# A change to a kernel

A Trainium2 kernel in Tile. Each change is traced through the code before it is run; then its result is given, and at the end why.

## The inputs

From the reference program:

~~~python
D_MODEL = 1024
BATCH = 1
SEQ = 1024
DEPTH = 1
GRID_W = 64
CTX_LEN = 256
N_DIR = 2
RET_HEADS = 4
RET_DK = 128
RET_DV = 128
RET_WIDTH = RET_HEADS * RET_DV
RET_CHUNK = 128
RWKV_HEADS = 8
RWKV_N = 64
RWKV_WIDTH = RWKV_HEADS * RWKV_N
DECAY_LORA = 32
AAA_LORA = 32
GATE_LORA = 96
D_FF = 2816
N_MOD = 9
ROPE_BASE = 10000.0
NORM_EPS = 1e-6
RET_GN_EPS = 1e-5
RWKV_GN_EPS = 64e-5
IN_SPLITS = (RET_WIDTH, 2 * RET_WIDTH, 3 * RET_WIDTH, 4 * RET_WIDTH,
             4 * RET_WIDTH + RWKV_WIDTH, 4 * RET_WIDTH + 2 * RWKV_WIDTH, 4 * RET_WIDTH + 3 * RWKV_WIDTH,
             4 * RET_WIDTH + 3 * RWKV_WIDTH + D_MODEL)
IN_WIDTH = 4 * RET_WIDTH + 3 * RWKV_WIDTH + 2 * D_MODEL
kernel_name = 'hybrid_retention_rwkv7_macaron_dit'
_first_inputs = setup_inputs
_narrow_inputs = setup_inputs
~~~

The reference program's inputs, by name, type and shape:

~~~text
x: float32 [1, 1024, 1024]
c: float32 [1, 1024]
ctx: float32 [1, 256, 1024]
c_ctx: float32 [1024]
w_mod: float32 [1, 1024, 9216]
b_mod: float32 [1, 9216]
g_ffn1: float32 [1, 1024]
ffn1_w_gate: float32 [1, 1024, 2816]
ffn1_w_up: float32 [1, 1024, 2816]
ffn1_w_down: float32 [1, 2816, 1024]
g_mix: float32 [1, 1024]
w_in: float32 [1, 1024, 5632]
ret_decay_logit: float32 [1, 2, 4]
w_ret_o: float32 [1, 512, 1024]
rwkv_mu_rkv: float32 [1, 3, 512]
rwkv_mu_x: float32 [1, 3, 1024]
rwkv_w0: float32 [1, 2, 512]
rwkv_w1: float32 [1, 2, 1024, 32]
rwkv_w2: float32 [1, 2, 32, 512]
rwkv_a0: float32 [1, 2, 512]
rwkv_a1: float32 [1, 2, 1024, 32]
rwkv_a2: float32 [1, 2, 32, 512]
rwkv_g1: float32 [1, 1024, 96]
rwkv_g2: float32 [1, 96, 512]
rwkv_k_k: float32 [1, 512]
rwkv_k_a: float32 [1, 512]
rwkv_r_k: float32 [1, 8, 64]
rwkv_ln_w: float32 [1, 512]
rwkv_ln_b: float32 [1, 512]
w_rwkv_o: float32 [1, 512, 1024]
w_out: float32 [1, 1024, 1024]
g_ffn2: float32 [1, 1024]
ffn2_w_gate: float32 [1, 1024, 2816]
ffn2_w_up: float32 [1, 1024, 2816]
ffn2_w_down: float32 [1, 2816, 1024]
g_final: float32 [1024]
~~~

## The kernel

This version passes the check below. Parts that the changes do not touch are left out, as marked.

~~~python
import math
from contextlib import ExitStack
import numpy as np
import concourse.bass as bass
import concourse.tile as tile
from concourse import mybir
from concourse.masks import make_identity
from concourse._compat import with_exitstack
F32 = mybir.dt.float32
F32R = mybir.dt.float32r
AF = mybir.ActivationFunctionType
ALU = mybir.AluOpType
PSUM = bass.MemoryType.PSUM
P = 128
D = 1024
KT = 8
TL = 1024
TC = 256
T = TL + TC
# ... lines 20 to 23 left out
class Kern:
# ... lines 25 to 38 left out
    def wpools(self, ctx, nraw, nsplit, parts=1, **k):
        self.wraw = ctx.enter_context(self.tc.tile_pool(name="wraw", bufs=nraw, **k))
        self.wspl = ctx.enter_context(self.tc.tile_pool(name="wspl", bufs=nsplit, **k))
        self.parts = parts
    def unit(self, src, shape=1):
        nc = self.nc
        hi = self.wspl.tile([P, 1024], F32R, tag="whi", name="whi")
        lo = self.wspl.tile([P, 1024], F32R, tag="wlo", name="wlo")
        n, k = 1024 // self.parts, shape // self.parts
        for i in range(self.parts):
            raw = self.wraw.tile([P, n], F32, tag="wraw", name="wraw")
            if shape == 1:
                nc.sync.dma_start(out=raw, in_=src)
            else:
                nc.sync.dma_start(out=raw.rearrange("p (k c) -> p k c", k=k), in_=src[:, i * k:(i + 1) * k])
            s = slice(i * n, (i + 1) * n)
            nc.scalar.activation(hi[:, s], raw, AF.Copy)
            nc.gpsimd.tensor_tensor(out=lo[:, s], in0=raw, in1=hi[:, s].bitcast(F32), op=ALU.subtract)
        return hi, lo
    def cols(self, w, c0):
        return self.unit(w[:, c0:c0 + P].rearrange("(k p) c -> p k c", p=P), KT)
    def mm3(self, ps, w, ws, x, xs, start, stop, full=None):
        mm = self.nc.tensor.matmul
        xs = (full, xs) if full else xs
        mm(ps, w[0][:, ws], x[0][xs], start=start, stop=False)
        mm(ps, w[0][:, ws], x[1][xs], start=False, stop=False)
        mm(ps, w[1][:, ws], x[0][xs], start=False, stop=stop)
# ... lines 66 to 86 left out
        ps = pp.tile([P, 512], F32, tag="nps", name="nps")
# ... lines 88 to 93 left out
    def modulate(self, h, u, c0, n, rb, sc, sh, pool, nt=4):
        nc = self.nc
        for k in range(KT):
            t = pool.tile([P, 512], F32, tag="nt", name="nt", bufs=nt)[:, :n]
            nc.vector.scalar_tensor_tensor(out=t, in0=h[:, k, c0:c0 + n], scalar=sc[:, k:k + 1], in1=rb, op0=ALU.mult, op1=ALU.mult)
            hi, lo = u[0][:, k, :n], u[1][:, k, :n]
# ... lines 100 to 111 left out
        for nm, n in names:
# ... lines 113 to 117 left out
        ps = pp.tile([P, 512], F32, tag="tp", name="vps")
# ... lines 119 to 122 left out
        for nm, n in names:
# ... lines 124 to 127 left out
        ps = [pm.tile([P, 512], F32, tag="modr%d" % j, name="modr%d" % j) for j in range(2)]
# ... lines 129 to 166 left out
                st["ps"] = pp.tile([P, 512], F32, tag=tag, name="modps")
# ... lines 168 to 190 left out
    def ffn(self, ctx, u, h, groups, wg, wu, wd, gates, G, extra=(), done=None, cut=512, **where):
        nc, tc = self.nc, self.tc
        hp = ctx.enter_context(tc.tile_pool(name="hid", bufs=G + 1, **where))
# ... lines 194 to 198 left out
        def hidden(g_, u_, grp):
# ... lines 200 to 209 left out
            hl = hp.tile([P, n], F32R, tag="hl%d" % c0, name="hl")
            nc.vector.tensor_tensor(out=hl, in0=s, in1=hh.bitcast(F32), op=ALU.subtract)
            return hh, hl
        def down(fs, grp, o=0, w=None):
            c0, n, v = grp
            w = w or n
            for m in range(KT):
                ps = pd.tile([P, 512], F32, tag="psd", name="psd")[:, :w]
                for i, (wd_, hid) in enumerate(fs):
                    self.mm3(ps, wd_, slice(m * P, (m + 1) * P), hid, slice(o, o + w), i == 0, i == len(fs) - 1, full=slice(None))
                hs = h[:, m, c0 + o:c0 + o + w]
                nc.vector.scalar_tensor_tensor(out=hs, in0=ps, scalar=gates()[v][:, m:m + 1], in1=hs, op0=ALU.mult, op1=ALU.add)
        cols = lambda f: (self.cols(wg, f * P), self.cols(wu, f * P))
        rows = lambda f: self.unit(wd[f * P:(f + 1) * P, :])
        pend, ready = [], None
        for f in range(NF - G):
            g_, u_ = cols(f)
            hid = [hidden(g_, u_, grp) for grp in groups]
# ... lines 228 to 230 left out
            if ready:
                for gi, grp in enumerate(groups):
                    down([(d, x[gi]) for d, x in ready], grp)
                ready = None
            pend.append((d_, hid))
# ... lines 236 to 248 left out
        for gi, grp in enumerate(groups):
            hid = []
            for j, (g_, u_) in enumerate(gu):
                hid.append(hidden(g_, u_, grp))
                if ready and j == 0:
                    for i, x in enumerate(groups):
# ... lines 255 to 260 left out
            todo.append((grp, list(zip(ds, hid))))
        finish(*todo.pop())
    def start(self, ctx, h, u):
        nc, tc, a = self.nc, self.tc, self.a
        sp = ctx.enter_context(tc.tile_pool(name="s0", bufs=2, side="right"))
        sm = ctx.enter_context(tc.tile_pool(name="s0w", bufs=1))
        pp = ctx.enter_context(tc.tile_pool(name="s0p", bufs=2, space=PSUM, side="right"))
        pm = ctx.enter_context(tc.tile_pool(name="s0m", bufs=1, space=PSUM))
        self.columns([("c", 8), ("c_ctx", 8)], sp, pp, nc.scalar, "vecc")
        self.cs = self.keep.tile([P, KT, 2], F32, tag="cs", name="cs")
# ... lines 271 to 273 left out
        def tokens(c0, j):
            tb = c0 // P + j
            xt = sp.tile([P, D], F32, tag="xt", name="xt")
            src = a["x"][0, tb * P:(tb + 1) * P, :] if tb < 8 else a["ctx"][0, (tb - 8) * P:(tb - 7) * P, :]
# ... lines 278 to 280 left out
            for half in range(2):
# ... lines 282 to 288 left out
                else:
                    nc.scalar.activation(to, of, AF.Copy)
# ... lines 291 to 299 left out
        for c0, n, v in GROUPS:
# ... lines 301 to 306 left out
    def ffn1(self, ctx, h, u, done):
        nc, tc, a = self.nc, self.tc, self.a
        gates, now = [], []
        sx = ctx.enter_context(ExitStack())
        def pools(name, bufs):
            now[:] = [sx.enter_context(tc.tile_pool(name=name, bufs=bufs, side="right")), sx.enter_context(tc.tile_pool(name=name + "p", bufs=1, space=PSUM, side="right"))]
        def swap():
            sx.close()
            pools("n2", 1)
        pools("modp", 3)
        def gate1():
            for p in self.mod_dve(2, 2, *now, "mps"):
                p()
            for v in range(2):
                g = self.keep.tile([P, 8], F32, tag="g1_%d" % v, name="g1_%d" % v)
                nc.vector.tensor_scalar(out=g, in0=self.mods[2][v], scalar1=0.5, scalar2=None, op0=ALU.mult)
                gates.append(g)
        side = [gate1]
        for ch in range(3, 9):
            side += self.mod_dve(ch, 2 if ch < 5 else 1, *now, "mps")
        side.append(swap)
# ... lines 328 to 333 stand in the diff
class Mixer:
    def __init__(self, K, cst):
        self.K, self.nc, self.tc, self.a, self.cst = K, K.nc, K.tc, K.a, cst
        self.dram = {}
    def scratch(self, ctx):
        pool = ctx.enter_context(self.tc.tile_pool(name="dram", bufs=1, space=bass.MemoryType.DRAM))
        for nm, shape in (("h", [P, KT, TL]), ("r", [4, P, TL]), ("k", [4, P, T]), ("v", [4, P, T]), ("kk", [4, P, T]), ("wa", [P, T]),
                          ("g", [4, P, TL]), ("q", [4, P, TL]), ("rk", [4, P, T]), ("rv", [4, P, T]), ("sg", [4, P, TL]),
                          ("gret", [KT, P, TL]), ("grw", [KT, P, TL]), ("ro", [4, P, TL]), ):
            self.dram[nm] = pool.tile(shape, F32, tag=nm, name="d_" + nm)
        for i in range(2):
            self.dram["u", i] = pool.tile([P, KT, T], F32, tag="u%d" % i, name="d_u%d" % i)
        for p in range(8):
            for nm, shape in (("bv", [4, P, P]), ("y", [P, 512]), ("rw", [4, P, P])):
                self.dram[nm, p] = pool.tile(shape, F32, tag=nm + str(p), name="d_" + nm + str(p))
    def split(self, hi, lo, src, eng=None):
        nc = self.nc
        nc.scalar.activation(hi, src, AF.Copy)
        (eng or nc.vector).tensor_tensor(out=lo, in0=src, in1=hi.bitcast(F32), op=ALU.subtract)
    def zero_pads(self, pad):
        nc = self.nc
        nc.gpsimd.memset(pad[:, 0:1], 0.0)
        nc.gpsimd.memset(pad[:, TL + 1:TL + 3], 0.0)
        nc.gpsimd.memset(pad[:, PADW - 1:PADW], 0.0)
    def lora(self, u, pool, pp, pk):
        nc, K, a = self.nc, self.K, self.a
        late = []
        mx = K.vec["rwkv_mu_x"]
        for part in range(2):
            ncol = P if part == 0 else 96
            groups = ALL if part == 0 else LAT
            raw = pool.tile([P, KT, P], F32, tag="lraw", name="lraw", bufs=1)[:, :, :ncol]
            if part == 0:
                for z in range(2):
                    for i, nm in enumerate(("rwkv_w1", "rwkv_a1")):
                        c0 = i * 64 + z * 32
                        nc.sync.dma_start(out=raw[:, :, c0:c0 + 32], in_=a[nm][0, z].rearrange("(k p) c -> p k c", p=P))
# ... lines 371 to 373 left out
            wb = pool.tile([P, KT, P], F32, tag="lwb", name="lwb", bufs=1)[:, :, :ncol]
            for k in range(KT):
# ... lines 376 to 378 left out
            wa = pool.tile([P, KT, P], F32, tag="lwa", name="lwa", bufs=1)[:, :, :ncol]
            nc.vector.scalar_tensor_tensor(out=wa, in0=wb, scalar=-2.0, in1=raw, op0=ALU.mult, op1=ALU.add)
            sp = []
            for w, nm in ((wa, "a"), (wb, "b")):
                hi = K.wspl.tile([P, KT, P], F32R, tag="whi", name="lhi")[:, :, :ncol]
                lo = K.wspl.tile([P, KT, P], F32R, tag="wlo", name="llo")[:, :, :ncol]
                self.split(hi, lo, w, nc.gpsimd)
                sp.append((hi, lo))
            def pr(ps, w, c0, n):
                for k in range(KT):
                    us = (slice(None), k, slice(0, n))
                    nc.tensor.matmul(ps, w[0][:, k], u[c0][0][us], start=k == 0, stop=False)
                    nc.tensor.matmul(ps, w[0][:, k], u[c0][1][us], start=False, stop=False)
                    nc.tensor.matmul(ps, w[1][:, k], u[c0][0][us], start=False, stop=k == KT - 1)
            pad = pool.tile([P, PADW], F32, tag="pad", name="lpad")[:ncol]
            self.zero_pads(pad)
            for c0, n in groups:
                ps = pp.tile([P, 512], F32, tag="mm", name="lps")[:ncol, :n]
                pr(ps, sp[1], c0, n)
                nc.scalar.activation(pad[:, pcol(c0):pcol(c0) + n], ps, AF.Copy)
            if part:
                g2 = pool.tile([P, 512], F32, tag="lt", name="g2")[:96]
                nc.sync.dma_start(out=g2, in_=a["rwkv_g2"][0])
                g2h, g2l = (pool.tile([P, 512], F32R, tag="g2" + s, name="g2" + s, bufs=1)[:96] for s in "hl")
                self.split(g2h, g2l, g2)
            for c0, n in groups:
                ps = pp.tile([P, 512], F32, tag="mm", name="lps")[:ncol, :n]
# ... lines 406 to 408 left out
                nc.vector.tensor_tensor(out=t, in0=pad[:, q0 - 1:q0 - 1 + n], in1=pad[:, q0 + 1:q0 + 1 + n], op=ALU.add)
                nc.vector.tensor_tensor(out=t, in0=t, in1=ps, op=ALU.add)
                if part == 0:
                    nc.scalar.activation(t[:64], t[:64], AF.Tanh)
                    nc.sync.dma_start(out=self.dram["wa"][:, c0:c0 + n], in_=t)
                    continue
                nc.scalar.activation(t, t, AF.Sigmoid)
                th, tl = (pool.tile([P, 512], F32R, tag="lg" + s, name="lg" + s)[:96] for s in "hl")
                self.split(th, tl, t)
                def out(c0=c0, n=n, th=th, tl=tl):
                    for hp in range(4):
                        ps = pk.tile([P, 512], F32, tag="kk", name="gps")
                        hs = slice(hp * P, (hp + 1) * P)
                        for j, (x, y) in enumerate(((g2h, th), (g2h, tl), (g2l, th))):
                            nc.tensor.matmul(ps, x[:, hs], y, start=j == 0, stop=j == 2)
                        o = pool.tile([P, 512], F32, tag="lo", name="lo")
                        nc.scalar.activation(o, ps, AF.Copy)
                        nc.sync.dma_start(out=self.dram["g"][hp, :, c0:c0 + n], in_=o)
                late.append(out)
        return late
    def rkv(self, u, pool, pp, pk):
        nc, K, a = self.nc, self.K, self.a
        mu = K.vec["rwkv_mu_rkv"]
        om = K.keep.tile([P, 12], F32, tag="om", name="om")
        nc.vector.tensor_scalar(out=om, in0=mu, scalar1=-1.0, scalar2=1.0, op0=ALU.mult, op1=ALU.add)
# ... lines 434 to 436 left out
        def heads(j, nm):
            for hp in range(4):
                groups = LAT if j == 0 else ALL
# ... lines 440 to 442 left out
                for c0, n in groups:
                    ps = pp.tile([P, 512], F32, tag="mm", name="rps")[:, :n]
                    K.proj(ps, w, u[c0], n)
                    nc.scalar.activation(pad[:, pcol(c0):pcol(c0) + n], ps, AF.Copy)
                s = pool.tile([P, T], F32, tag="rs", name="rs", bufs=3)
                c = j * 4 + hp
                for t0, n in ((0, TL), (TL, TC))[:1 if j == 0 else 2]:
                    o = pcol(t0)
                    sv, pv = s[:, t0:t0 + n], pad[:, o:o + n]
                    nc.vector.tensor_tensor(out=sv, in0=pad[:, o - 1:o - 1 + n], in1=pad[:, o + 1:o + 1 + n], op=ALU.add)
                    nc.scalar.activation(pv, pv, AF.Copy, scale=om[:, c:c + 1])
                    nc.vector.scalar_tensor_tensor(out=sv, in0=sv, scalar=hm[:, c:c + 1], in1=pv, op0=ALU.mult, op1=ALU.add)
                    nc.sync.dma_start(out=self.dram[nm][hp, :, t0:t0 + n], in_=sv)
                if late:
                    late.pop(0)()
                if j == 1:
                    late.append(lambda hp=hp, s=s: self.unit_keys(hp, s, pool, pk))
# ... lines 460 to 465 left out
    def unit_keys(self, hp, k, pool, pp):
        nc, K = self.nc, self.K
        kc = K.vec["rwkv_k_k"][:, hp:hp + 1]
        for c0, n in ALL:
            ks = k[:, c0:c0 + n]
            sq, x, y = (pool.tile([P, 512], F32, tag="kk%d" % i, name="kk%d" % i, bufs=1)[:, :n] for i in range(3))
            nc.scalar.activation(sq, ks, AF.Square, scale=kc)
# ... lines 473 to 479 left out
            nc.vector.tensor_scalar(out=x, in0=x, scalar1=-0.5, scalar2=1.5, op0=ALU.mult, op1=ALU.add)
            nc.vector.tensor_tensor(out=y, in0=y, in1=x, op=ALU.mult)
            nc.vector.scalar_tensor_tensor(out=y, in0=ks, scalar=kc, in1=y, op0=ALU.mult, op1=ALU.mult)
            nc.sync.dma_start(out=self.dram["kk"][hp, :, c0:c0 + n], in_=y)
    def groups(self, which, u, here=False):
        for c0, n in which:
            for k in range(KT):
                for i in range(2):
                    if not here:
                        self.nc.sync.dma_start(out=u[i][:, k, :n].bitcast(F32), in_=self.dram["u", i][:, k, c0:c0 + n])
            yield c0, n, u
            here = False
    def block(self, u, n, col, pp):
        ps = pp.tile([P, 512], F32, tag="f", name="fps")[:, :n]
        self.K.proj(ps, self.K.cols(self.a["w_in"][0], col), u, n)
# ... lines 495 to 501 stand in the diff
                for k in ("cos", "sin"):
                    cs[k] = pool.tile([P, 512], F32, tag=k, name=k, bufs=1)
                    nc.sync.dma_start(out=cs[k], in_=a["cst_" + k][:, c0:c0 + n])
            for hd in range(4):
                for i, nm in enumerate(("q", "rk", "rv", "sg")):
                    if i in (0, 3) and not lat:
                        continue
                    ps = self.block(u, n, 512 * i + hd * P, pp)
                    t = pool.tile([P, 512], F32, tag="gs", name="gs")[:, :n]
                    if i == 3:
                        nc.scalar.activation(t, ps, AF.Tanh, scale=0.5)
                        nc.vector.scalar_tensor_tensor(out=t, in0=t, scalar=1.0, in1=ps, op0=ALU.add, op1=ALU.mult)
                    else:
                        nc.scalar.activation(t, ps, AF.Copy)
                    if i < 2 and lat:
                        sw = pool.tile([P, 512], F32, tag="rsw", name="rsw", bufs=1)
                        for b in range(0, P, 64):
                            nc.sync.dma_start(out=sw[b:b + 32], in_=t[b + 32:b + 64])
                            nc.sync.dma_start(out=sw[b + 32:b + 64], in_=t[b:b + 32])
                        nc.gpsimd.tensor_tensor(out=sw, in0=sw, in1=cs["sin"], op=ALU.mult)
                        nc.vector.tensor_tensor(out=t, in0=t, in1=cs["cos"], op=ALU.mult)
# ... lines 523 to 529 stand in the diff
                    g = pool.tile([P, 512], F32, tag="gs", name="gs")
                    self.nc.scalar.activation(g, ps, AF.Tanh, scale=0.5)
                    self.nc.sync.dma_start(out=self.dram[nm][m, :, c0:c0 + n], in_=g)
def host_consts():
    f = np.float32
    t = np.arange(TL)
    inv = (f(10000.0) ** (-np.arange(32, dtype=f) / f(32))).astype(f)
    cos, sin = np.empty((P, TL), f), np.empty((P, TL), f)
    for b, pos in ((0, t // 64), (64, t % 64)):
        ang = (pos.astype(f)[None, :] * inv[:, None]).astype(f)
        c, s = np.cos(ang).astype(f), np.sin(ang).astype(f)
        cos[b:b + 32] = cos[b + 32:b + 64] = c
# ... lines 542 to 551 left out
    for z in range(2):
        ta, tr = (t if z == 0 else 63 - t), t
        ja, jr = (j if z == 0 else 63 - j), j
        for e in range(2):
            A, R = slice(ab(e), ab(e) + 64), slice(64 - ab(e), 128 - ab(e))
# ... lines 557 to 565 left out
class Rwkv(Mixer):
    def consts_b(self, keep):
        nc, K, a, cst = self.nc, self.K, self.a, self.cst
# ... lines 569 to 574 left out
        nc.vector.tensor_scalar(out=self.ka2[:, 4:8], in0=v["rwkv_k_a"], scalar1=-1.0, scalar2=1.0, op0=ALU.mult, op1=ALU.add)
# ... lines 576 to 589 left out
    def prep(self, s, z, ring, tmp, pp):
        nc, K = self.nc, self.K
        TT = nc.vector.tensor_tensor
        p = PAIRS[z][s]
        lat, t0 = p < 8, p * P
        v4 = lambda x: x.rearrange("p h (c t) -> p h c t", t=C)
        wat = tmp.tile([P, P], F32, tag="wat", name="wat")
        nc.sync.dma_start(out=wat, in_=self.dram["wa"][:, t0:t0 + P])
        d = {}
        for nm in ("r", "k", "v", "kk")[0 if lat else 1:]:
            d[nm] = tmp.tile([P, 4, P], F32, tag="in_" + nm, name="in_" + nm)
            nc.sync.dma_start(out=d[nm], in_=self.dram[nm][:, :, t0:t0 + P].rearrange("h p t -> p h t"))
        w = tmp.tile([P, 8, 65], F32, tag="w", name="w", bufs=2)
        wi = tmp.tile([P, 8, 65], F32, tag="wi", name="wi", bufs=2)
        ta = tmp.tile([P, 4, P], F32, tag="ta", name="ta", bufs=2)
        m = tmp.tile([P, 4, P], F32, tag="m", name="m", bufs=2)
        pad, o = (0, 1) if z == 0 else (64, 0)
        for i in range(2):
            ps = pp.tile([P, 4, P], F32, tag="mm", name="l2ps")
            rs = slice(64 * i + 32 * z, 64 * i + 32 * z + 32)
            for hp in range(4):
                nc.tensor.matmul(ps[:, hp], self.w2[rs, hp * P:(hp + 1) * P], wat[rs], start=True, stop=True, tile_position=(rs.start, 0))
            for hp in range(4):
                b = self.hw0[:, 8 * i + 4 * z + hp:8 * i + 4 * z + hp + 1]
                nc.scalar.activation((ta if i else m)[:, hp], ps[:, hp], AF.Tanh, scale=0.5, bias=b)
        nc.scalar.activation(ta, ta, AF.Identity, scale=-0.5, bias=self.cc[:, 2:3])
# ... lines 616 to 618 left out
        for x, sgn in ((w, 0), (wi, 1)):
            nc.gpsimd.memset(x[:, :, pad:pad + 1], 0.0)
            nc.scalar.activation(x[:, :, o:o + C], th, AF.Exp, scale=(0.5 if sgn else -0.5) * CE, bias=self.cc[:, sgn:sgn + 1])
            x = rev(x.rearrange("p c t -> p (c t)"))
            nc.vector.tensor_tensor_scan(x, x, one, 0.0, op0=ALU.mult, op1=ALU.add)
# ... lines 624 to 626 left out
        bk = tmp.tile([P, 4, 4, C], F32, tag="bk", name="bk")
# ... lines 628 to 634 left out
        for hp in range(4):
            nc.scalar.activation(m[:, hp], ta[:, hp], AF.Identity, scale=self.ka2[:, hp:hp + 1], bias=self.ka2[:, 4 + hp:5 + hp])
# ... lines 637 to 644 left out
            pss = [pp.tile([P, 2, 2, P], F32, tag="mm", name="gps") for h in range(2)]
# ... lines 646 to 662 left out
            ps = pp.tile([P, 4, P], F32, tag="mm", name="bops")
# ... lines 664 to 670 left out
            ps = pp.tile([P, 2, 2, P], F32, tag="mm", name="btps")
# ... lines 672 to 676 left out
        ps = pp.tile([P, 4, P], F32, tag="mm", name="vtps")
# ... lines 678 to 707 left out
    def join(self, g, tmp, pq):
        nc, K = self.nc, self.K
        tt = tmp.tile([P, 8, 32], F32, tag="tt", name="tt")
        for e in range(2):
            of, os = ab(e), ab(e) + 32
            rf, rs = slice(of, of + 32), slice(os, os + 32)
# ... lines 714 to 721 left out
            for q in range(8):
                nc.tensor.matmul(psx[rf, q], tt[rs, q], gb(rs, q, rs), start=True, stop=True, tile_position=(os, of))
            nc.vector.tensor_copy(out=g[rf, e, :, :, rs].rearrange("p a b t -> p (a b) t"), in_=psx[rf])
    def chain(self, un, z, y, first, last, tmp, ps_):
        nc = self.nc
        p, ar, g, bt, wv, pc = (un[k] for k in ("p", "ar", "g", "bt", "wv", "pc"))
        mm = nc.tensor.matmul
        hc = [slice(64 * h, 64 * h + 64) for h in range(2)]
# ... lines 730 to 732 left out
        for e in (0, 1) if z == 0 else (1, 0):
            A, R = slice(ab(e), ab(e) + 64), slice(64 - ab(e), 128 - ab(e))
            q = ps_.tile([P, 4, P], F32, tag="q", name="q")
            qr, ac = (slice(0, P), slice(0, P)) if lat else (A, A)
            for hp in range(4):
                mm(q[qr, hp], ar[:, hp, e, ac], S[:, hp], start=hp == 0, stop=False)
            for hp, h in every:
                mm(q[A, hp, hc[h]], g[R, e, hp, h, A], wv[R, hp, e, hc[h]], start=False, stop=(hp, h) == (3, 1))
            qa = tmp.tile([P, 4, P], F32, tag="qa", name="qa")
            nc.scalar.activation(qa[A], q[A], AF.Copy)
            us = ps_.tile([P, 4, P], F32, tag="us", name="u")
            for hp, h in every:
                mm(us[A, hp, hc[h]], g[A, e, hp, h, A], qa[A, hp, hc[h]], start=True, stop=True)
            nc.scalar.activation(wv[A, :, e], us[A], AF.Copy)
            if not (last and e == 1 - z):
                st = us.rearrange("p h v -> p (h v)")[:, :256].rearrange("p (h v) -> p h v", h=4)
                for hp, h in every:
                    mm(st[hc[h], hp], bt[:, hp, e, hc[h]], wv[:, hp, e, hc[h]], start=True, stop=True)
                for h in range(2):
                    nc.gpsimd.tensor_tensor(out=S[hc[h], :, hc[h]], in0=S[hc[h], :, hc[h]], in1=pc[hc[h], e::2].unsqueeze(2).to_broadcast([64, 4, 64]), op=ALU.mult)
                for h in range(2):
                    nc.vector.tensor_tensor(out=S[hc[h], :, hc[h]], in0=S[hc[h], :, hc[h]], in1=st[hc[h]], op=ALU.add)
            if lat:
                for hp, h in every:
                    mm(q[R, hp, hc[h]], g[:, e, hp, h, R], wv[:, hp, e, hc[h]], start=False, stop=(hp, h) == (3, 1))
                if first:
                    nc.scalar.activation(y[R], f4(q[R]), AF.Copy)
                else:
                    nc.vector.tensor_tensor(out=y[R], in0=y[R], in1=f4(q[R]), op=ALU.add)
            yield
    def readout(self, p, y, tmp, pp):
        nc, K = self.nc, self.K
        t0 = p * P
        b3 = [P, 8, 64]
        y3 = y.rearrange("p (h v) -> p h v", v=64)
        mu = tmp.tile([P, 8], F32, tag="ymu", name="ymu")
        nc.vector.tensor_reduce(out=mu, in_=y3, axis=mybir.AxisListType.X, op=ALU.add)
        nc.vector.tensor_scalar(out=mu, in0=mu, scalar1=1.0 / 64, scalar2=None, op0=ALU.mult)
        nc.vector.tensor_tensor(out=y3, in0=y3, in1=mu.unsqueeze(2).to_broadcast(b3), op=ALU.subtract)
        sq = tmp.tile(b3, F32, tag="ysq", name="ysq", bufs=1)
        nc.scalar.activation(sq, y3, AF.Square)
        var = tmp.tile([P, 8], F32, tag="yvar", name="yvar")
        nc.vector.tensor_reduce(out=var, in_=sq, axis=mybir.AxisListType.X, op=ALU.add)
        nc.vector.tensor_scalar(out=var, in0=var, scalar1=1.0 / 64, scalar2=64e-5, op0=ALU.mult, op1=ALU.add)
        rs = K.rsqrt(tmp, var, 8, "yr")
        nc.vector.tensor_tensor(out=y3, in0=y3, in1=rs.unsqueeze(2).to_broadcast(b3), op=ALU.mult)
        ps = pp.tile([P, 4, P], F32, tag="us", name="ytps")
# ... lines 780 to 782 left out
        for hp in range(4):
            nc.vector.tensor_scalar(out=o[:, hp], in0=ps[:, hp], scalar1=K.vec["rwkv_ln_w"][:, hp:hp + 1], scalar2=K.vec["rwkv_ln_b"][:, hp:hp + 1], op0=ALU.mult, op1=ALU.add)
        x = y.rearrange("p (h t) -> p h t", h=4)
        for src, op in ((self.dram["bv", p], ALU.add), (self.dram["g"][:, :, t0:t0 + P], ALU.mult)):
            nc.sync.dma_start(out=x, in_=src.rearrange("h p t -> p h t"))
            nc.gpsimd.tensor_tensor(out=o, in0=o, in1=x, op=op)
        nc.sync.dma_start(out=self.dram["rw", p].rearrange("h p t -> p h t"), in_=o)
    def recurrences(self, ctx):
        nc, tc = self.nc, self.tc
        pool = lambda nm, bufs, **k: ctx.enter_context(tc.tile_pool(name=nm, bufs=bufs, **k))
        tmp, ring, ct = pool("btmp", 1), pool("bring", 4), pool("bct", 2)
        self.scr = pool("bscr", 2, space=bass.MemoryType.DRAM)
        pp, pc = (pool(nm, 2, space=PSUM) for nm in ("bpp", "bpc"))
        items = [(s, z) for s in range(10) for z in range(2)]
        un, seen = {}, set()
        def ready(i):
            s, z = items[i]
            un[i] = self.prep(s, z, ring, tmp, pp)
            self.inverse(un[i]["g"], nc.vector, tmp)
# ... lines 802 to 804 left out
        for s in range(10):
            old, ys, late, runs = late, [], [], []
            for z in range(2):
                u = un[2 * s + z]
                p, y = u["p"], None
                if p < 8:
                    y = ct.tile([P, 512], F32, tag="y", name="y", bufs=3)
                    if p in seen:
                        nc.sync.dma_start(out=y, in_=self.dram["y", p])
                    ys.append((p, y))
                runs.append(self.chain(u, z, y, p not in seen, s == 9, ct, pc))
                self.join(u["g"], tmp, pc)
                next(runs[z])
            for p, y in old:
                self.readout(p, y, ct, pc)
            for x in runs:
                next(x)
            for p, y in ys:
                if p in seen:
                    late.append((p, y))
                else:
                    nc.sync.dma_start(out=self.dram["y", p], in_=y)
                    seen.add(p)
            for i in (2 * s + 3, 2 * s + 4):
                if i < 20:
# ... lines 830 to 853 stand in the diff
        nc.scalar.dma_start(out=x, in_=a["ret_decay_logit"][0].rearrange("z h -> (z h)").unsqueeze(0).to_broadcast([P, 8]))
        t = [pool.tile([P, 8], F32, tag="gt%d" % i, name="gt%d" % i) for i in range(5)]
        nc.vector.scalar_tensor_tensor(out=t[0], in0=x, scalar=-1.0, in1=x, op0=ALU.mult, op1=ALU.min)
        nc.scalar.activation(t[0], t[0], AF.Exp)
        nc.vector.tensor_scalar(out=t[1], in0=t[0], scalar1=1.0, scalar2=None, op0=ALU.add)
        nc.scalar.activation(t[2], t[1], AF.Ln)
        nc.vector.tensor_scalar(out=t[1], in0=t[1], scalar1=-1.0, scalar2=None, op0=ALU.add)
        nc.vector.tensor_scalar(out=t[3], in0=t[1], scalar1=0.0, scalar2=None, op0=ALU.is_equal)
        nc.vector.tensor_tensor(out=t[2], in0=t[2], in1=t[3], op=ALU.add)
        nc.vector.tensor_tensor(out=t[1], in0=t[1], in1=t[3], op=ALU.add)
        nc.vector.reciprocal(out=t[4], in_=t[1])
        nc.vector.tensor_tensor(out=t[2], in0=t[2], in1=t[4], op=ALU.mult)
        nc.vector.tensor_tensor(out=t[2], in0=t[2], in1=t[0], op=ALU.mult)
        lg = keep.tile([P, 8], F32, tag="lg", name="lg")
        nc.vector.scalar_tensor_tensor(out=lg, in0=x, scalar=0.0, in1=t[2], op0=ALU.min, op1=ALU.subtract)
        self.dchunk = keep.tile([P, 8], F32, tag="dchunk", name="dchunk")
        nc.scalar.activation(self.dchunk, lg, AF.Exp, scale=128.0)
        ks = 128 ** -0.5
        cst = {}
        for k in ("idx", "dqe", "dif", "tri"):
            cst[k] = pool.tile(list(a["cst_" + k].shape), F32, tag="c_" + k, name="c_" + k)
            nc.scalar.dma_start(out=cst[k], in_=a["cst_" + k])
        self.dk = keep.tile([P, 8], F32, tag="dk", name="dk")
        for z in range(2):
            nc.scalar.activation(self.dk[:, 4 * z:4 * z + 4], lg[:, 4 * z:4 * z + 4], AF.Exp, scale=cst["idx"][:, z:z + 1])
        nc.vector.tensor_scalar(out=self.dk, in0=self.dk, scalar1=ks, scalar2=None, op0=ALU.mult)
        self.dq, self.gm = [], []
        for hd in range(4):
            row = []
            for z in range(2):
                d = keep.tile([P, P], F32, tag="dq%d_%d" % (z, hd), name="dq%d_%d" % (z, hd))
                nc.scalar.activation(d, cst["dqe"][:, z], AF.Exp, scale=lg[:, 4 * z + hd:4 * z + hd + 1])
# ... lines 886 to 892 stand in the diff
            nc.vector.tensor_tensor(out=m, in0=m, in1=m2, op=ALU.add)
            self.gm.append(m)
    def retention(self, hd, pool, pp):
        nc, K = self.nc, self.K
        four = lambda nm: pp.tile([P, 4, P], F32, tag="f", name=nm)
        q = pool.tile([P, TL], F32, tag="rq", name="rq")
        k = pool.tile([P, T], F32, tag="rk", name="rk")
        vt = pool.tile([P, 10, P], F32, tag="rkt", name="rvt", bufs=2)
        sg = pool.tile([P, TL], F32, tag="rsg", name="rsg")
        nc.sync.dma_start(out=vt, in_=self.dram["rv"][hd].rearrange("p (b t) -> p b t", t=P))
        for x, nm in ((k, "rk"), (q, "q"), (sg, "sg")):
            nc.sync.dma_start(out=x, in_=self.dram[nm][hd])
        blocks = [(b0, min(4, 10 - b0)) for b0 in range(0, 10, 4)]
        vh = pool.tile([P, 10, P], F32, tag="rv", name="rv")
        for b0, nb in blocks:
# ... lines 908 to 910 left out
            nc.scalar.activation(vh[:, b0:b0 + nb], ps[:, :nb], AF.Copy)
        kt = [pool.tile([P, 10, P], F32, tag="rkt", name="rkt", bufs=2) for z in range(2)]
        for b0, nb in blocks:
# ... lines 914 to 916 left out
            for z in range(2):
                nc.scalar.activation(kt[z][:, b0:b0 + nb], ps[:, :nb], AF.Copy, scale=self.dk[:, 4 * z + hd:4 * z + hd + 1])
        st = [pool.tile([P, 8, P], F32, tag="rst%d" % z, name="rst%d" % z) for z in range(2)]
        for z, seq in enumerate(([8, 9] + list(range(7)), [9, 8] + list(range(7, 0, -1)))):
            cur = None
            for s0 in range(0, 9, 4):
                ps = four("stps")
                for j, c in enumerate(seq[s0:s0 + 4]):
                    nc.tensor.matmul(ps[:, j], kt[z][:, c], vh[:, c], start=True, stop=True)
                for j in range(min(4, 9 - s0)):
                    s = s0 + j
# ... lines 928 to 930 left out
                    else:
                        dst = st[z][:, (s - 1) if z == 0 else (8 - s)]
                        nc.vector.scalar_tensor_tensor(out=dst, in0=cur, scalar=self.dchunk[:, 4 * z + hd:4 * z + hd + 1], in1=ps[:, j], op0=ALU.mult, op1=ALU.add)
# ... lines 934 to 936 left out
        for c0 in (0, 4):
# ... lines 938 to 942 left out
            nc.vector.tensor_tensor(out=pm, in0=ps, in1=self.gm[hd].unsqueeze(1).to_broadcast([P, 4, P]), op=ALU.mult)
            qd = [pool.tile([P, 4, P], F32, tag="rqd%d" % z, name="rqd") for z in range(2)]
            for z, eng in ((0, nc.vector), (1, nc.gpsimd)):
                eng.tensor_tensor(out=qd[z], in0=q4, in1=self.dq[hd][z].unsqueeze(1).to_broadcast([P, 4, P]), op=ALU.mult)
# ... lines 947 to 951 left out
            nc.scalar.activation(yt[:, c0:c0 + 4], py, AF.Copy)
# ... lines 953 to 956 left out
        ve = pool.tile([P, 8], F32, tag="rve", name="rve")
        nc.vector.tensor_scalar(out=ve, in0=mv[:, :, 1], scalar1=1e-5, scalar2=None, op0=ALU.add)
        rs = K.rsqrt(pool, ve, 8, "rr")
        nc.vector.tensor_scalar(out=rs, in0=rs, scalar1=0.5, scalar2=None, op0=ALU.mult)
        for c0 in (0, 4):
            ps = four("ytps")
            for j in range(4):
                c = c0 + j
                nc.vector.tensor_scalar(out=yt[:, c], in0=yt[:, c], scalar1=mv[:, c, 0:1], scalar2=rs[:, c:c + 1], op0=ALU.subtract, op1=ALU.mult)
                nc.tensor.transpose(ps[:, j], yt[:, c], K.ident)
            cs = slice(c0 * P, (c0 + 4) * P)
# ... lines 968 to 1006 stand in the diff
            ws = [(m, K.cols(self.a["w_out"][0], m * P)) for m in ms]
            for c0, n in LAT:
                for m, w in ws:
                    hs = h[:, m, c0:c0 + n]
                    nc.sync.dma_start(out=hs, in_=self.dram["h"][:, m, c0:c0 + n])
                    ps = pp.tile([P, 512], F32, tag="mm", name="ops")
                    K.proj(ps, w, u[c0], n)
                    nc.vector.scalar_tensor_tensor(out=hs, in0=ps, scalar=K.mods[5][0][:, m:m + 1], in1=hs, op0=ALU.mult, op1=ALU.add)
                if ms[-1] == KT - 1:
                    done(c0, n)
    def final(self, h, out, c0, n, pool, pn, pp, gf):
        nc, K = self.nc, self.K
        nb = n // P
        r = K.inv_rms(K.sum_squares(h, c0, n, pool, pn), nb, pool)
        for b in range(nb):
            o = pool.tile([P, 2, 512], F32, tag="o", name="o", bufs=2)
            t0 = c0 + b * P
            for half in range(2):
                ps = pp.tile([P, 512], F32, tag="gu", name="fps")
                for j in range(4):
                    nc.tensor.transpose(ps[:, j * P:(j + 1) * P], h[:, half * 4 + j, t0:t0 + P], K.ident)
                nc.vector.scalar_tensor_tensor(out=o[:, half], in0=ps, scalar=r[:, b:b + 1], in1=gf[:, half * 512:half * 512 + 512], op0=ALU.mult, op1=ALU.mult)
            nc.sync.dma_start(out=out[0, t0:t0 + P, :], in_=o.rearrange("p a b -> p (a b)"))
@with_exitstack
def tile_kernel(ctx, tc, a, out):
    nc = tc.nc
    K = Kern(tc, a)
    K.mods, K.vec = {}, {}
    M = Rest(K, {})
    M.scratch(ctx)
    K.keep = ctx.enter_context(tc.tile_pool(name="keep", bufs=1))
    K.ident = K.keep.tile([P, P], F32, tag="ident", name="ident")
    make_identity(nc, K.ident)
    K.ones = K.keep.tile([P, 2], F32, tag="ones", name="ones")
    nc.vector.memset(K.ones, 1.0)
    def consts(names, pool):
        for k in names:
            t = pool.tile(list(a["cst_" + k].shape), F32, tag="c_" + k, name="c_" + k)
            nc.scalar.dma_start(out=t, in_=a["cst_" + k])
            M.cst[k] = t
    right = lambda ctx, nm: ctx.enter_context(tc.tile_pool(name=nm, bufs=1, side="right"))
    left = lambda ctx, nm, bufs=1: ctx.enter_context(tc.tile_pool(name=nm, bufs=bufs))
    banks = lambda ctx, nm, bufs, **k: ctx.enter_context(tc.tile_pool(name=nm, bufs=bufs, space=PSUM, **k))
    hl = lambda pool, c0, n, t="": (pool.tile([P, KT, n], F32R, tag="uh" + t, name="uh"), pool.tile([P, KT, n], F32R, tag="ul" + t, name="ul"))
    s0, s1, s2 = ExitStack(), ExitStack(), ExitStack()
    u0 = right(s0, "u0")
    u = {0: hl(u0, 0, 512)}
    p1 = right(s1, "u1")
    for c0, n, v in GROUPS[1:]:
        u[c0] = hl(p1, c0, n, str(c0))
    h = right(s2, "h").tile([P, KT, T], F32, tag="h", name="h")
    K.wpools(s1, 2, 4)
    with ExitStack() as s:
        K.start(s, h, u)
    def mixer_in(pool, pp, c0, n):
        v = 0 if c0 < TL else 1
        if v == 0:
            nc.sync.dma_start(out=M.dram["h"][:, :, c0:c0 + n], in_=h[:, :, c0:c0 + n])
# ... lines 1065 to 1068 left out
        for i in range(2):
            nc.sync.dma_start(out=M.dram["u", i][:, :, c0:c0 + n], in_=u[c0][i].bitcast(F32))
    with ExitStack() as s:
        K.ffn1(s, h, u, mixer_in)
    s2.close()
    with ExitStack() as s:
        pp, pk = banks(s, "app", 6), banks(s, "apk", 2)
        kp, sp = left(s, "ak"), left(s, "a1", 2)
        consts(("blk",), kp)
        M.rkv(u, sp, pp, pk)
    s1.close()
    with ExitStack() as s:
        pf = banks(s, "bpf", 2, side="right")
        with ExitStack() as s1:
            kp = left(s1, "bk")
# ... lines 1084 to 1100 stand in the diff
    w2, (K.wraw, K.wspl) = (K.wraw, K.wspl), w1
    n3, n3p = left(s3, "n3"), banks(s3, "n3p", 2, side="right")
    sc = K.scale_of(K.vec["g_ffn2"], K.mods[7][0], "sc3")
    g2 = K.keep.tile([P, 8], F32, tag="g2", name="g2")
    nc.vector.tensor_scalar(out=g2, in0=K.mods[8][0], scalar1=0.5, scalar2=None, op0=ALU.mult)
    M.residual(u, h, pp, lambda c0, n: K.modulate(h, u[c0], c0, n, K.norm_rows(h, c0, n, n3, n3p), sc, K.mods[6][0], n3, 3))
    K.wraw, K.wspl = w2
    sw.close()
    s1.close()
    s3.close()
    with ExitStack() as s:
        fp, pn = left(s, "ftmp"), banks(s, "fpp", 1)
        gf = fp.tile([P, D], F32, tag="gf", name="gf")
        nc.scalar.dma_start(out=gf, in_=a["g_final"].unsqueeze(0).to_broadcast([P, D]))
        K.ffn(s, u, h, GROUPS[:2], a["ffn2_w_gate"][0], a["ffn2_w_up"][0], a["ffn2_w_down"][0], lambda: [g2], 2,
              done=lambda c0, n: M.final(h, out, c0, n, fp, pn, K.pg, gf), cut=256, side="right")
    s2.close()
    rs.close()
_INS = ["x", "c", "ctx", "c_ctx", "w_mod", "b_mod", "g_ffn1", "ffn1_w_gate", "ffn1_w_up", "ffn1_w_down", "g_mix", "w_in",
        "ret_decay_logit", "w_ret_o", "rwkv_mu_rkv", "rwkv_mu_x", "rwkv_w0", "rwkv_w1", "rwkv_w2", "rwkv_a0", "rwkv_a1",
        "rwkv_a2", "rwkv_g1", "rwkv_g2", "rwkv_k_k", "rwkv_k_a", "rwkv_r_k", "rwkv_ln_w", "rwkv_ln_b", "w_rwkv_o", "w_out",
        "g_ffn2", "ffn2_w_gate", "ffn2_w_up", "ffn2_w_down", "g_final"]
def kernel(**inputs):
# ... lines 1124 to 1137 left out
    out = nc.dram_tensor("out_0_dram", (1, TL, D), F32, kind="ExternalOutput").ap()
# ... lines 1139 to 1142 left out
~~~

## The check

Each version is built for the chip and then run in the instruction-level simulator with its race detector on. The run must end, and the outputs must be finite and agree with the reference within bounds. A version can fail by a data race, a semaphore race, a deadlock, NaN or inf, wrong values, a read of memory that it has not written, or a refusal by the build. The simulator fills memory that was never written with NaN and refuses most reads of bytes that still belong to an earlier tile. Tile gives a tile its slot at its first write; tiles of one tag take their slots in the order in which the code first writes them, while other ready work may be reordered; a deadlock over slots is found when the kernel is built. The race detector takes semaphore waits and drains, with what follows from them, as order. Queue order serves between TensorE's matmuls and transposes, except in the row-tile case below; on another engine it does not order a compute instruction's write after an earlier compute instruction's read, whatever the distance. It also counts as data races, when nothing orders them, two engines on one PSUM bank and 32-partition quadrant, reads included; two matmuls from different row tiles of one tiling mode into one bank and quadrant; and two Pool instructions in which different Q7 cores both read or both write the same 16 partitions, the cores being counted from each operand's start partition. A wait on an engine's compute instruction covers its earlier compute instructions. Most reads of SBUF or PSUM bytes last written under another tensor's name are refused, padding included.

## Change 1, to the kernel above

~~~diff
--- before.py
+++ after.py
@@ -328,6 +328,7 @@
         self.ffn(ctx, u, h, GROUPS, a["ffn1_w_gate"][0], a["ffn1_w_up"][0], a["ffn1_w_down"][0], lambda: gates, 1, side, lambda c0, n: done(*now, c0, n))
 LAT = ((0, 512), (512, 512))
 ALL = ((0, 512), (512, 512), (1024, 256))
+TURN = (ALL[0], ALL[2], ALL[1])
 PADW = 1284
 def pcol(c0):
     return c0 + 1 if c0 < TL else c0 + 3
@@ -495,7 +496,7 @@
         return ps
     def qkvg(self, u, pool, pp):
         nc, a = self.nc, self.a
-        for c0, n, u in self.groups(ALL, u, True):
+        for c0, n, u in self.groups(TURN, u, True):
             lat = c0 < TL
             if lat:
                 cs = {}
@@ -523,7 +524,7 @@
                         nc.vector.tensor_tensor(out=t, in0=t, in1=sw, op=ALU.add)
                     nc.sync.dma_start(out=self.dram[nm][hd, :, c0:c0 + n], in_=t)
     def gates(self, u, pool, pp):
-        for c0, n, u in self.groups(LAT, u):
+        for c0, n, u in self.groups(LAT[::-1], u, True):
             for m0, nm in ((3584, "gret"), (4608, "grw")):
                 for m in range(8):
                     ps = self.block(u, n, m0 + m * P, pp)
@@ -830,24 +831,19 @@
                     ready(i)
         for p, y in late:
             self.readout(p, y, ct, pc)
-    def fill(self, su, u, pf):
+    def fill(self, u, pf):
         rpool = lambda ctx, nm, bufs: ctx.enter_context(self.tc.tile_pool(name=nm, bufs=bufs, side="right"))
-        with ExitStack() as s1:
-            self.K.wpools(s1, 2, 2, 2, side="right")
-            self.qkvg(u, rpool(s1, "qkvg", 2), pf)
-        su.close()
-        with ExitStack() as s1:
-            rk = rpool(s1, "rkeep", 1)
-            with ExitStack() as s2:
-                self.gammas(rk, rpool(s2, "gtmp", 1))
-            rt = rpool(s1, "rtmp", 1)
-            for hd in range(4):
-                self.retention(hd, rt, pf)
-        with ExitStack() as s1:
-            up = rpool(s1, "u", 1)
-            u = [up.tile([P, KT, 512], F32R, tag="u" + s, name="u" + s) for s in "hl"]
-            self.K.wpools(s1, 2, 2, 2, side="right")
-            self.gates(u, rpool(s1, "gates", 2), pf)
+        for f in (self.qkvg, self.gates):
+            with ExitStack() as s1:
+                self.K.wpools(s1, 2, 2, 2, side="right")
+                f(u, rpool(s1, f.__name__, 2), pf)
+    def retentions(self, ctx, pp):
+        rpool = lambda nm, bufs: ctx.enter_context(self.tc.tile_pool(name=nm, bufs=bufs, side="right"))
+        rk = rpool("rkeep", 1)
+        self.gammas(rk, rk)
+        rt = rpool("rtmp", 1)
+        for hd in range(4):
+            self.retention(hd, rt, pp)
     def gammas(self, keep, pool):
         nc, a = self.nc, self.a
         x = keep.tile([P, 8], F32, tag="gx", name="gx")
@@ -886,7 +882,7 @@
                 row.append(d)
             self.dq.append(row)
             m = keep.tile([P, P], F32, tag="gm%d" % hd, name="gm%d" % hd)
-            m2 = pool.tile([P, P], F32, tag="gm2", name="gm2")
+            m2 = pool.tile([P, P], F32, tag="gmz", name="gmz")
             for z, o in ((0, m), (1, m2)):
                 nc.scalar.activation(o, cst["dif"][:, z], AF.Exp, scale=lg[:, 4 * z + hd:4 * z + hd + 1])
                 nc.vector.scalar_tensor_tensor(out=o, in0=o, scalar=ks, in1=cst["tri"][:, z], op0=ALU.mult, op1=ALU.mult)
@@ -968,39 +964,44 @@
             nc.vector.tensor_tensor(out=sg[:, cs], in0=sg[:, cs], in1=ps.rearrange("p c t -> p (c t)"), op=ALU.mult)
             nc.sync.dma_start(out=self.dram["ro"][hd, :, cs], in_=sg[:, cs])
 class Rest(Rwkv):
-    def merge(self, u, ctx):
-        nc, tc, K, a = self.nc, self.tc, self.K, self.a
-        big, pool, pp = ctx
-        hl = lambda nm: (big.tile([P, 4, TL], F32R, tag=nm + "h", name=nm + "h"), big.tile([P, 4, TL], F32R, tag=nm + "l", name=nm + "l"))
-        ro, rw = hl("ro"), hl("rw")
-        for x, nm in ((ro, "ro"), (rw, "rw")):
-            for c0, n in LAT:
-                for k in range(4):
-                    t = pool.tile([P, 512], F32, tag="t0", name="t0")
-                    if nm == "ro":
-                        nc.sync.dma_start(out=t, in_=self.dram[nm][k, :, c0:c0 + n])
-                    else:
-                        for j in range(4):
-                            nc.sync.dma_start(out=t[:, j * P:(j + 1) * P], in_=self.dram[nm, c0 // P + j][k])
-                    self.split(x[0][:, k, c0:c0 + n], x[1][:, k, c0:c0 + n], t)
+    def heads_in(self, nm, big, pool):
+        x = big.tile([P, 4, TL], F32R, tag="h", name=nm + "h"), big.tile([P, 4, TL], F32R, tag="l", name=nm + "l")
+        for c0, n in LAT:
+            for k in range(4):
+                t = pool.tile([P, 512], F32, tag="t0", name="t0")
+                if nm == "ro":
+                    self.nc.sync.dma_start(out=t, in_=self.dram[nm][k, :, c0:c0 + n])
+                else:
+                    for j in range(4):
+                        self.nc.sync.dma_start(out=t[:, j * P:(j + 1) * P], in_=self.dram[nm, c0 // P + j][k])
+                self.split(x[0][:, k, c0:c0 + n], x[1][:, k, c0:c0 + n], t)
+        return x
+    def heads_out(self, x, wo, gate, pool, pp, out):
+        nc, K = self.nc, self.K
         for m in range(KT):
             if m % 2 == 0:
-                ws = [K.unit(a[nm][0][:, m * P:(m + 2) * P].rearrange("(k p) c -> p k c", p=P), 4) for nm in ("w_ret_o", "w_rwkv_o")]
+                w = K.unit(self.a[wo][0][:, m * P:(m + 2) * P].rearrange("(k p) c -> p k c", p=P), 4)
             for c0, n in LAT:
-                ts = []
-                for nm, w, x in (("gret", ws[0], ro), ("grw", ws[1], rw)):
-                    gt = pool.tile([P, 512], F32, tag=nm, name=nm)
-                    nc.sync.dma_start(out=gt, in_=self.dram[nm][m, :, c0:c0 + n])
-                    ps = pp.tile([P, 512], F32, tag="mm", name="rwps")
-                    for k in range(4):
-                        o = k * 256 + m % 2 * P
-                        K.mm3(ps, w, slice(o, o + P), x, (slice(None), k, slice(c0, c0 + n)), k == 0, k == 3)
-                    nc.vector.scalar_tensor_tensor(out=gt, in0=gt, scalar=1.0, in1=ps, op0=ALU.add, op1=ALU.mult)
-                    ts.append(gt)
-                nc.vector.tensor_tensor(out=ts[0], in0=ts[0], in1=ts[1], op=ALU.add)
-                hi, lo = (x[:, m] for x in u[c0])
-                nc.scalar.activation(hi, ts[0], AF.Copy, scale=0.5)
-                nc.vector.scalar_tensor_tensor(out=lo, in0=ts[0], scalar=0.5, in1=hi.bitcast(F32), op0=ALU.mult, op1=ALU.subtract)
+                gt = pool.tile([P, 512], F32, tag="gt", name=gate)
+                nc.sync.dma_start(out=gt, in_=self.dram[gate][m, :, c0:c0 + n])
+                ps = pp.tile([P, 512], F32, tag="mm", name="rwps")
+                for k in range(4):
+                    o = k * 256 + m % 2 * P
+                    K.mm3(ps, w, slice(o, o + P), x, (slice(None), k, slice(c0, c0 + n)), k == 0, k == 3)
+                out(m, c0, n, gt, ps)
+    def merge_rwkv(self, h, big, pool, pp):
+        def out(m, c0, n, gt, ps):
+            self.nc.vector.scalar_tensor_tensor(out=h[:, m, c0:c0 + n], in0=gt, scalar=1.0, in1=ps, op0=ALU.add, op1=ALU.mult)
+        self.heads_out(self.heads_in("rw", big, pool), "w_rwkv_o", "grw", pool, pp, out)
+    def merge_ret(self, h, u, big, pool, pp):
+        nc = self.nc
+        def out(m, c0, n, gt, ps):
+            nc.vector.scalar_tensor_tensor(out=gt, in0=gt, scalar=1.0, in1=ps, op0=ALU.add, op1=ALU.mult)
+            nc.vector.tensor_tensor(out=gt, in0=gt, in1=h[:, m, c0:c0 + n], op=ALU.add)
+            hi, lo = (x[:, m] for x in u[c0])
+            nc.scalar.activation(hi, gt, AF.Copy, scale=0.5)
+            nc.vector.scalar_tensor_tensor(out=lo, in0=gt, scalar=0.5, in1=hi.bitcast(F32), op0=ALU.mult, op1=ALU.subtract)
+        self.heads_out(self.heads_in("ro", big, pool), "w_ret_o", "gret", pool, pp, out)
     def residual(self, u, h, pp, done):
         nc, K = self.nc, self.K
         for ms in ((0, 1), (2, 3, 4), (5, 6, 7)):
@@ -1084,17 +1085,21 @@
             consts(("blk", "msk"), kp)
             M.consts_b(kp)
             M.recurrences(s1)
-        M.fill(s0, u[0], pf)
-        s1, s2 = ExitStack(), ExitStack()
-        pp = banks(s1, "cpp", 6)
-        m_in = left(s2, "cbig"), left(s2, "ctmp", 2), pp
-        rs, sw = ExitStack(), ExitStack()
-        h = right(rs, "h").tile([P, KT, TL], F32, tag="h", name="h")
-        pool = right(rs, "u")
-        u = {c0: hl(pool, c0, n, str(c0)) for c0, n in LAT}
-        K.wpools(sw, 2, 3, side="right")
-        M.merge(u, m_in)
-        s2.close()
+        M.fill(u[0], pf)
+        s0.close()
+    s1, s2, sw, rs = ExitStack(), ExitStack(), ExitStack(), ExitStack()
+    pp = banks(s1, "cpp", 4)
+    h = right(rs, "h").tile([P, KT, TL], F32, tag="h", name="h")
+    tmp, rw = left(s2, "ctmp", 3), left(s2, "crw")
+    with ExitStack() as s:
+        M.retentions(s, banks(s, "rp", 4))
+        K.wpools(s, 2, 3, side="right")
+        M.merge_rwkv(h, rw, tmp, pp)
+    pool = right(rs, "u")
+    u = {c0: hl(pool, c0, n, str(c0)) for c0, n in LAT}
+    K.wpools(sw, 2, 3, side="right")
+    M.merge_ret(h, u, left(s2, "cro"), tmp, pp)
+    s2.close()
     w1 = K.wraw, K.wspl
     s2, s3 = ExitStack(), ExitStack()
     K.wpools(s2, 2, 6)
~~~

### Trace

1. The diff, hunk by hunk.
 - `TURN` is the group order 0, 1024, 512.
 - `qkvg` iterates `TURN`. `gates` iterates `LAT[::-1]` with `here=True`, on the caller's `u`.
 - `fill` loses `su`, the retention block and the second `u` pool. `retentions` becomes separate and calls `self.gammas(rk, rk)`.
 - In `gammas`, tag `gm2` becomes `gmz`.
 - `merge` is divided into `heads_in`, `heads_out`, `merge_rwkv` and `merge_ret`, with the rwkv part parked in `h`.
 - In `tile_kernel`, `pf` closes before the merge. `cpp` has 4 banks and `rp` has 4; `ctmp` has 3 buffers; `crw` and `cro` replace `cbig`.

2. Does `u` hold the right group at each point of `fill`? In `groups`, `if not here` skips the load only for the first group, because `here = False` follows the first `yield`. Trip 0 of `qkvg` is (0, 512), and `u[0]` holds group 0 from `hl(u0, 0, 512)`. Trip 1 is (1024, 256): columns :256 are loaded and `block` uses `n` = 256. Trip 2 is (512, 512): all 512 columns are overwritten from `dram["u", i][:, k, 512:1024]`. `gates` then starts with (512, 512) without a load, which is what remains in place, and its second trip loads (0, 512). `mixer_in` stores each group into `dram["u", i]`. The stale columns 256..511 left after trip 1 are overwritten before any read. The values are right.

3. Does the new order upset `cs`? On trips 0 and 2 `lat` is true, and `cos` and `sin` are loaded for that `c0` into a tag with bufs=1. On trip 1 `cs` is read only under `if i < 2 and lat`, so it is untouched. The second `cos` tile is first written on trip 2, after the readers of the first in code order. It closes.

4. The lifetime of `u[0]`: previously `su.close()` ran between the two phases. Now `s0.close()` runs after `M.fill(u[0], pf)`, so `gates` reads a live tile. The DMA overwrite after the TensorE reads is a write-after-read on one tile, which Tile tracks and gives a semaphore. The `f.__name__` values are "qkvg" and "gates". Each `with` closes its right-side pools above `u0`, in stack order.

5. Does `gammas(rk, rk)` make tags collide? With one pool of bufs=1 the tags are gx, gt0..gt4, lg, dchunk, c_idx, c_dqe, c_dif, c_tri, dk, dq0_0..dq1_3, gm0..gm3 and the m2 tag. Under the old name, `"gm%d" % 2` = "gm2" would have shared a slot with m2. With `gmz` all are distinct. `gmz` takes four tiles in turn; each is consumed by the add into `m` before the next is first written, so its single slot is enough. `lg` differs from `gt%d`. No cycle.

6. PSUM: `pf` closes with `with ExitStack() as s`. Then `cpp` has tag `mm` × 4 = 4 banks, and `rp` has tag `f` × 4. Previously retention ran in `pf` with 2 buffers beside `bpp` and `bpc`, and `pf` and `cpp` then made 2 + 6 = 8. A second retention tag in `pf` would have made 4 + 6 = 10 banks, so `f` is the only one. The new total is 8, which the Trainium skill's PSUM page gives as all the banks of a partition. `rp` closes before `n3p` takes 2, so 4 + 2 fits at that point. `retention` holds at most a few `f` tiles and worked with 2.

7. SBUF at `merge_ret`, in bytes per partition. `crw` is 2 × 16384 = 32768 and is still open; `cro` is 32768. `ctmp` is tags t0 and gt × 3 × 2048 = 12288. `h` is 32768. `u` is 4 × 16384 = 65536. `wpools(2, 3)` is 2 × 4096 + 3 × 8192 = 32768. The sum is 208896, against about 208 KiB, which leaves about 3,900 for `keep`. Is that a refusal? The old merge held `cbig` (ro and rw, h and l) 65536, `ctmp` with tags t0, gret and grw × 2 × 2048 = 12288, then `h`, `u` and weights as now: also 208896. `keep` gains no tile, so the peak is unchanged and the passing layout shows that it fits.

8. SBUF in the retention phase: `ctmp` 12, `crw` 32, `h` 32 and weights 32 make 108 KiB. `rtmp` prints rq 4, rk 5, rkt 10, rsg 4, rv 5, rst 8, rqd 4, plus yt, pm and small tiles, near 50. `rkeep` is about 10. The sum is near 170, well below the limit even with the hidden tiles.

9. Pool stack order. Right: `h` (rs), then rkeep, rtmp, wraw and wspl (s), all closed by `with`; then "u" (rs) and the weights (sw). Left: ctmp, crw, then cro, all in `s2`, which closes together before `s2` is rebound. `sw` closes before `rs`. Nothing closes out of order.

10. `heads_in` and `heads_out`. Tags "h" and "l" are used once in `crw` and once in `cro`, so bufs=1 is enough. `K.unit(..., 4)` with parts=1 gives n = 1024, k = 4 and rows of 256; `o = k * 256 + m % 2 * P` picks the half: m=0, k=0 gives 0..128; m=1, k=3 gives 896..1024. The last m=7 uses the unit of m=6. There are four units over 3 slots, and each is released after its odd m. `w` is bound at m=0 and stays for m=1.

11. Who writes `h` before `merge_ret` reads it? `merge_rwkv` writes `h[:, m, c0:c0 + n]` for m = 0..7 and both groups of `LAT`, which is all 8 × 1024. The read `in1=h[:, m, c0:c0 + n]` is VectorE, SBUF to SBUF, starting at partition 0. Afterwards `residual` DMAs into `hs`; that write-after-read is on the same tile and Tile orders it.

12. Values: the old path formed ((gret+1)·ro + (grw+1)·rw)·0.5, split into hi and lo. The new path forms the same sum, with `in1=h` in place of `ts[1]`. `gt` is updated in place: multiply by `ps`, add `h`, then hi by ScalarE, then lo. Each `out` gets its own `gt` from 3 slots, first written by DMA in code order. VectorE has one PSUM input, `ps`, in each instruction.

13. DRAM sources: `ro` is written by `retention`, before `merge_ret`; `rw` by `readout` in `recurrences`; `gret` and `grw` by `gates`. All precede their reads in code, through DRAM tiles that Tile tracks. Call arguments: `merge_ret(h, u, big, pool, pp)` gets `u` the new dict, `cro`, `tmp` and `pp`; `merge_rwkv` gets `rw`, the pool. They match.

14. Pool engine: retention's `nc.gpsimd` multiply and the `lo` subtract of `unit` both span all 128 partitions from 0, so each Q7 core keeps its own 16.

15. No fault was found. The riskiest new access is `gates` reading `u[0]` unloaded for group 512. `TURN` ending in `ALL[1]` closes it. The tightest total is unchanged to the byte. A pass is forecast.

Verdict before the run: it passes the check (chance of passing: 88 in 100).

### Result

The version passed the check.

## Why change 1 passed

A near version deadlocked:

~~~text
DeadlockException: Deadlock detected!
Tile gm2_20008 (needed by I-20011, InstActivation from kernel.py::887) is waiting for a slot of tag 'gm2' (without tag= or offset=, a tile's tag is its name) of pool 'rkeep' (bufs=1); all of that tag's slots are held by gm2_20007.
Tile rq_20634 (needed by I-20640, InstDMACopy from kernel.py::900) is waiting for a slot of tag 'rq' (without tag= or offset=, a tile's tag is its name) of pool 'rtmp' (bufs=1); all of that tag's slots are held by rq_20432.
Tile rqd_20570 (needed by I-20572, InstTensorTensor from kernel.py::942) is waiting for a slot of tag 'rqd0' of pool 'rtmp' (bufs=1); all of that tag's slots are held by rqd_20533.
[cut]
~~~

From that version to this one:

~~~diff
--- before.py
+++ after.py
@@ -883,5 +883,5 @@
             self.dq.append(row)
             m = keep.tile([P, P], F32, tag="gm%d" % hd, name="gm%d" % hd)
-            m2 = pool.tile([P, P], F32, tag="gm2", name="gm2")
+            m2 = pool.tile([P, P], F32, tag="gmz", name="gmz")
             for z, o in ((0, m), (1, m2)):
                 nc.scalar.activation(o, cst["dif"][:, z], AF.Exp, scale=lg[:, 4 * z + hd:4 * z + hd + 1])
~~~

The place where it could most easily have broken is the call `self.gammas(rk, rk)`. It passes one pool, `rkeep`, as both `keep` and `pool`. Before the change these were two pools, `rkeep` and `gtmp`, so `tag="gm%d" % hd` at `hd` = 2 and the scratch tile's literal tag `gm2` lay in different pools and could not meet.

With one pool of bufs=1 and the old name, all five `gm2` requests would fall on one slot: four scratch tiles and the kept mask of head 2. `self.gm.append(m)` keeps that mask for `retention`, which reads `self.gm[hd]` after `gammas` has ended. The kept `m` takes the slot, and the scratch tile of the same head is then written by `nc.scalar.activation(o, cst["dif"][:, z], ...)` while `m` still awaits `in1=m2`. The message says so: `gm2_20008`, needed by an InstActivation, waits for tag `gm2` of pool `rkeep` (bufs=1), held by `gm2_20007`. The message gives no head, but the two tile numbers are consecutive, and only at `hd` = 2 does the code request two tiles of tag `gm2` in a row, so the holder is the mask and the waiter the scratch tile of head 2. The `rq` and `rqd0` lines are likely consequences.

`tag="gmz"` separates the two. The deciding rule, that tiles of one tag share the pool's slots, comes from the message.

On a chip. No chip run of this version is shown, and a pass in the simulator leaves that open.

The trace in hindsight. Step 5 decided it: it derived `"gm%d" % 2` = "gm2", saw the clash with m2, and closed it with `gmz`. The near version's run confirms that hazard.

No step that the verdict rests on is false. Step 12 misstates one detail: `ps` is not an input of each VectorE instruction but only of the multiply; the add of `h` and the `lo` instruction have no PSUM input, which the limit of one also allows. Recounted: step 7's terms, 32768 + 32768 + 12288 + 32768 + 65536 + 32768, give 208896; the old merge gives the same. Step 10's four units and step 6's eight banks hold.

Step 6 inferred retention's single PSUM tag from the old bank total, and step 8 estimated hidden tiles; both rest partly on left-out lines. The pass settles that the build accepts banks and space. Step 5 named the collision without saying what it would cause.

To carry over. When a change passes one pool for two roles that had separate pools, expand every computed tag and compare it with the literal tags, since equal tags in a bufs=1 pool can deadlock when one tile outlives the other's first write.
